# A change to a kernel

A Trainium2 kernel in Tile. Each change is traced through the code before it is run; then its result is given, and at the end why.

## The inputs

From the reference program:

~~~python
D_MODEL = 1024
BATCH = 1
SEQ = 512
DEPTH = 2
DEC_BATCH = 1
DEC_SEQ = 256
PAST_LEN = 128
N_MIXERS = 2
N_ATTN_LAYERS = (DEPTH + 1) // 2
N_FNET_LAYERS = DEPTH // 2
DA_HEADS = 8
DA_HEAD_DIM = D_MODEL // DA_HEADS // 2
ROPE_THETA = 10000.0
Q_BLOCK = 128
FNET_GROUPS = 4
FNET_GROUP_DIM = D_MODEL // FNET_GROUPS
MEM_TOKENS = 256
XA_HEADS = 4
XA_HEAD_DIM = D_MODEL // XA_HEADS
D_FF = 2816
CONV_WIDTH = 3
NORM_EPS = 1e-6
SUBLN_EPS = 1e-5
kernel_name = "hybrid_diffattn_fnet_encoder"
_drawn_inputs = setup_inputs
def setup_inputs(seed: int = 0) -> dict:
    key = jax.random.key(seed)
    ks = jax.random.split(key, 28)
    D, F = D_MODEL, D_FF
    def w(k, shape, fan_in):
        return jax.random.normal(k, shape, jnp.float32) * (fan_in ** -0.5)
    def gain(k, shape):
        return 1.0 + 0.05 * jax.random.normal(k, shape, jnp.float32)
    return {
        "x_prompt": jax.random.normal(ks[0], (BATCH, SEQ, D), jnp.float32),
        "x_sample": jax.random.normal(ks[1], (DEC_BATCH, DEC_SEQ, D), jnp.float32),
        "mem_prompt": jax.random.normal(ks[2], (BATCH, MEM_TOKENS, D), jnp.float32),
        "mem_sample": jax.random.normal(ks[3], (DEC_BATCH, MEM_TOKENS, D), jnp.float32),
        "norm_mix_g": gain(ks[4], (DEPTH, D)),
        "norm_xattn_g": gain(ks[5], (DEPTH, D)),
        "norm_mem_g": gain(ks[6], (DEPTH, D)),
        "norm_ffn_g": gain(ks[7], (DEPTH, D)),
        "final_norm_g": gain(ks[8], (D,)),
        "attn_w_qkv": w(ks[9], (N_ATTN_LAYERS, D, 3 * D), D),
        "attn_lambda_q1": 0.1 * jax.random.normal(ks[10], (N_ATTN_LAYERS, DA_HEAD_DIM), jnp.float32),
        "attn_lambda_k1": 0.1 * jax.random.normal(ks[11], (N_ATTN_LAYERS, DA_HEAD_DIM), jnp.float32),
        "attn_lambda_q2": 0.1 * jax.random.normal(ks[12], (N_ATTN_LAYERS, DA_HEAD_DIM), jnp.float32),
        "attn_lambda_k2": 0.1 * jax.random.normal(ks[13], (N_ATTN_LAYERS, DA_HEAD_DIM), jnp.float32),
        "attn_subln_g": gain(ks[14], (N_ATTN_LAYERS, 2 * DA_HEAD_DIM)),
        "attn_w_o": w(ks[15], (N_ATTN_LAYERS, D, D), D),
        "fnet_w_in": w(ks[16], (N_FNET_LAYERS, D, D), D),
        "fnet_w_out": w(ks[17], (N_FNET_LAYERS, D, D), D),
        "xattn_w_q": w(ks[18], (DEPTH, D, D), D),
        "xattn_w_kv": w(ks[19], (DEPTH, D, 2 * D), D),
        "xattn_w_o": w(ks[20], (DEPTH, D, D), D),
        "ffn_w_up": w(ks[21], (DEPTH, D, 2 * F), D),
        "ffn_conv_w": w(ks[22], (DEPTH, CONV_WIDTH, F), CONV_WIDTH),
        "ffn_conv_b": 0.02 * jax.random.normal(ks[23], (DEPTH, F), jnp.float32),
        "ffn_w_down": w(ks[24], (DEPTH, F, D), F),
    }
def setup_inputs(seed=0):
    import zlib
    import numpy as np
    out = dict(_drawn_inputs(seed))
    spreads = {}
    factors = {'norm_xattn_g': 8.0, 'norm_mem_g': 6.307, 'attn_lambda_q1': 8.0, 'ffn_conv_b': 4.632}
    for name, (base, spread) in spreads.items():
        noise = np.random.default_rng([zlib.crc32(name.encode()), seed]).standard_normal(out[name].shape)
        drawn = base * np.exp(spread * noise) if base else spread * noise
        out[name] = __import__('jax').numpy.asarray(drawn.astype(out[name].dtype))
    for name, factor in factors.items():
        out[name] = (out[name] * factor).astype(out[name].dtype)
    return out
~~~

## The kernel

This version passes the check below. Parts that the changes do not touch are left out, as marked.

~~~python
import math
from contextlib import ExitStack, contextmanager
from itertools import chain
import concourse.bass as bass
import concourse.tile as tile
from concourse import mybir
from concourse.masks import make_identity
from concourse._compat import with_exitstack
F32 = mybir.dt.float32
F32R = mybir.dt.float32r
AF = mybir.ActivationFunctionType
ALU = mybir.AluOpType
AX = mybir.AxisListType
PSUM = bass.MemoryType.PSUM
P = 128
D = 1024
KC = D // P
SP_, SS_ = 512, 256
T = SP_ + SS_
M = 512
GROUPS = ((0, SP_), (SP_, SS_))
NTC = T // P
DFF = 2816
NFF = DFF // P
DA_HEADS = 8
XA_HEADS = 4
FG = 4
EPS = 1e-6
SUB_EPS = 1e-5
LAMBDA_INIT = 0.8 - 0.6 * math.exp(-0.3 * 0)
# ... lines 31 to 37 stand in the diff
V_CW = 73
V_CB = V_CW + 2 * 3 * NFF
# ... lines 40 to 46 stand in the diff
@with_exitstack
def trunk_kernel(ctx: ExitStack, tc: tile.TileContext, a: dict):
    nc = tc.nc
    f32 = lambda ap: ap.bitcast(F32)
    def move(out, in_):
        nc.sync.dma_start(out=f32(out), in_=f32(in_))
    cpool = ctx.enter_context(tc.tile_pool(name="cpool", bufs=1))
    wpool = ctx.enter_context(tc.tile_pool(name="wpool", bufs=1))
    pages = ctx.enter_context(tc.tile_pool(name="pages", bufs=1))
    small = ctx.enter_context(tc.tile_pool(name="small", bufs=1))
# ... lines 57 to 65 left out
    def col(c, n=1):
        return vec[:, c:c + n]
    def dram(name, shape):
        return tc.dram_tile(shape, F32, name=name)
    q_scr = dram("q_scr", [DA_HEADS, 2, 2, 64, T])
    k_scr = dram("k_scr", [DA_HEADS, 2, 2, 64, T])
    o_scr = dram("o_scr", [DA_HEADS, 2, P, T])
    v_scr = dram("v_scr", [2, NTC, P, D])
    xk_scr = [dram(f"xk_scr{i}", [2, KC, P, M]) for i in range(2)]
    xv_scr = [dram(f"xv_scr{i}", [2, 4, P, D]) for i in range(2)]
# ... lines 76 to 81 stand in the diff
        with tc.tile_pool(name=f"ps_{name}", bufs=1, space=PSUM, reuse_waits="tile") as pool:
            phase.append((pool, counts))
            yield
            phase.pop()
    phase = []
    def bank(tag, name):
        pool, counts = phase[-1]
        return pool.tile([P, 512], F32, tag=tag, name=name, bufs=counts[tag])
    def psg(name):
        return bank("g", name)
    def pss(name):
        return bank("s", name)
    def page(which, name, width=T):
        return pages.tile([P, 2 * NS], F32R, tag=which, name=name, bufs=16)[:, :width]
# ... lines 96 to 105 stand in the diff
        for i in range(pieces):
            ks = slice(i * k // pieces, (i + 1) * k // pieces)
            nc.sync.dma_start(out=raw[:, ks], in_=src[:, ks])
            nc.scalar.copy(out=hi[:, ks], in_=raw[:, ks])
            eng.tensor_tensor(out=lo[:, ks], in0=raw[:, ks], in1=f32(hi[:, ks]), op=ALU.subtract)
        return hi, lo
    def mm3(ps, w, x, first, last):
        (wh, wl), (xh, xl) = w, x
# ... lines 114 to 119 stand in the diff
            mm3(ps, (w[0][:, kc, :], w[1][:, kc, :]),
                (acts[kc][0][:, sl], acts[kc][1][:, sl]), kc == 0, kc == n - 1)
            yield 3 * (sl.stop - sl.start) / 2400
    def gemm(ps, w, acts, sl):
        for _ in gemm_steps(ps, w, acts, sl):
            pass
# ... lines 126 to 130 left out
    def split(hi, lo, src):
        nc.scalar.copy(out=hi, in_=src)
        nc.vector.tensor_tensor(out=lo, in0=src, in1=f32(hi), op=ALU.subtract)
    def scaled_split(hi, lo, src, g):
        nc.scalar.activation(hi, src, AF.Copy, scale=g)
        nc.vector.scalar_tensor_tensor(out=lo, in0=src, scalar=g, in1=f32(hi),
                                       op0=ALU.mult, op1=ALU.subtract)
    class Stats:
        def __init__(self, name, width=T):
            self.name = name
            self.acc = small.tile([P, T], F32, tag="acc", name=f"acc_{name}", bufs=1)
            self.seen = set()
            self.rs = small.tile([P, NTC], F32, tag="rs", name=f"rs_{name}", bufs=3)
            self.n = 0
        def add(self, src, off, n, pool=None):
            self.n += 1
            sl = slice(off, off + n)
            if off not in self.seen:
                self.seen.add(off)
                nc.scalar.activation(self.acc[:, sl], src, AF.Square)
                return
            sq = (pool or small).tile([P, n if pool else 512], F32, tag="sq", name=f"sq_{self.name}{self.n}", bufs=1 if pool else 2)
            nc.scalar.activation(sq[:, :n], src, AF.Square)
            nc.gpsimd.tensor_tensor(out=self.acc[:, sl], in0=self.acc[:, sl], in1=sq[:, :n],
                                    op=ALU.add)
        def finish(self, groups=GROUPS):
            for off, n in groups:
                j0, nj = off // P, n // P
                rstd(self.rs[:, j0:j0 + nj], self.acc, off, nj, D, EPS, f"{self.name}{off}")
            return self.rs
# ... lines 161 to 177 left out
    def bcast_all(rs, pool, name, groups=GROUPS, tag="rbc", bufs=1, width=T):
        rb = pool.tile([P, width], F32, tag=tag, name=name, bufs=bufs)
        for off, n in groups:
            pb = pss(f"pb_{name}{off}")
            bcast_rows(pb, rs[:, off // P:(off + n) // P], n // P)
            nc.scalar.copy(out=rb[:, off:off + n], in_=pb[:, :n])
        return rb
    def new_acts(which, name):
        return [(page(which, f"{name}h{c}"), page(which, f"{name}l{c}")) for c in range(KC)]
    def mem_prepare(pool, layer, which, rbc_m):
        acts = []
# ... lines 189 to 198 left out
    def spill(pool, tag, bufs, ps, dst_hi, dst_lo, name, scale=None):
        n = ps.shape[-1]
        hi = pool.tile([P, 512], F32, tag=tag, name=f"sph_{name}", bufs=bufs)[:, :n].bitcast(F32R)
        lo = pool.tile([P, 512], F32, tag=tag, name=f"spl_{name}", bufs=bufs)[:, :n].bitcast(F32R)
# ... lines 203 to 211 left out
        def load(b):
            name, parts = blocks[b]
            return [load_w(src, KC * P // n, n, f"{name}{i}", False) for i, (src, n) in enumerate(parts)]
# ... lines 215 to 243 left out
    def residual(new, name, weights, acts, x_src, x_dst, each):
        tiles = []
        for n in range(KC):
            w = load_w(weights(n), KC, P, f"{name}w{n}")
            x = new(f"{name}x{n}")
            nc.sync.dma_start(out=x, in_=x_src(n))
            for off, ln in GROUPS:
                sl = slice(off, off + ln)
                ps = psg(f"{name}{n}_{off}")
                gemm(ps[:, :ln], w, acts, sl)
                nc.vector.tensor_tensor(out=x[:, sl], in0=ps[:, :ln], in1=x[:, sl], op=ALU.add)
                each(n, x, off, ln)
            if x_dst is not None:
                nc.sync.dma_start(out=x_dst[n], in_=x)
            tiles.append(x)
        return tiles
    def feed(stats, acts, gcol):
        def each(n, xn, off, ln):
            sl = slice(off, off + ln)
            scaled_split(acts[n][0][:, sl], acts[n][1][:, sl], xn[:, sl], col(gcol + n))
            stats.add(xn[:, sl], off, ln)
        return each
    def cross_attention(layer, acts, finish, pq, po):
        with tc.tile_pool(name=f"xa{layer}", bufs=1, reuse_waits="tile") as pool:
# ... lines 268 to 290 left out
            def softmax(h, u, kt):
                nm = f"{layer}_{h}{u}"
# ... lines 293 to 308 left out
                for qc in range(2):
                    nc.scalar.activation(p[:, qc], sc[:, qc], AF.Exp, bias=mx[:, qc:qc + 1],
                                         scale=rs16[:, 2 * u + qc:2 * u + qc + 1],
# ... lines 312 to 317 left out
            def transposed(h, u, p):
                nm = f"{layer}_{h}{u}"
# ... lines 320 to 339 left out
            units = [(h, u) for h in range(XA_HEADS) for u in range(3)]
            heads, prev = {}, None
            fill = iter(())
            for h, u in units + [(None, None)]:
                now = None
                if h is not None:
                    if h not in heads:
                        run(fill)
                        fill = chain(query(2 * h + 2), query(2 * h + 3)) if h < XA_HEADS - 1 else iter(())
                        heads[h] = load_head(h)
                    now = h, u, softmax(h, u, heads[h][0])
                run(fill, XSLICES[0])
                if prev is not None:
                    pt = transposed(*prev)
                run(fill, XSLICES[1])
                if prev is not None:
                    values(*prev[:2], pt, heads[prev[0]][1])
# ... lines 357 to 436 stand in the diff
    acts_a = new_acts("pa", "xa")
    a_banks = ExitStack()
    a_banks.enter_context(banks("a", g=3, c=3, s=2))
    with tc.tile_pool(name="a", bufs=1, reuse_waits="tile") as pool:
        def load_x(c):
            t = f32(page("pb", f"xc{c}"))
            nc.sync.dma_start(out=t, in_=a["xT"][:, c, :])
            return t
        xs = [load_x(0)]
        w_first = [load_w(a["qk"][0, 0, 0], KC, P, "q0a", pieces=2)]
# ... lines 447 to 449 left out
        for c in range(KC):
            for off, ln in GROUPS:
                sl = slice(off, off + ln)
                scaled_split(acts_a[c][0][:, sl], acts_a[c][1][:, sl], xs[c][:, sl], col(V_MIX + c))
        st = Stats("x0")
# ... lines 455 to 457 left out
        lamv = pool.tile([P, 512], F32, tag="t1", name="lamv", bufs=2)[:, :256].rearrange("p (k d) -> p k d", k=4)
# ... lines 459 to 479 left out
        def project(hp, isk, w=None):
            nm = f"{'k' if isk else 'q'}{hp}"
# ... lines 482 to 484 left out
            for off, ln in GROUPS:
                sl = slice(off, off + ln)
# ... lines 487 to 492 left out
                for i, (u, v, op) in enumerate(((pa, pb, ALU.subtract), (pb, pa, ALU.add))):
                    t1 = pool.tile([P, 512], F32, tag="t1", name=f"t1{nm}{off}{i}", bufs=2)
# ... lines 495 to 602 left out
        def normed(h, u, ro, osb):
# ... lines 604 to 611 left out
            parts = [pool.tile([P, 256], F32R, tag="ot", name=f"ot{h}{u}{j}", bufs=4) for j in range(2)]
# ... lines 613 to 616 left out
        heads, ps_, aTs, sums, late = {}, {}, {}, {}, {}
        ov = None
        for i in range(len(tiles) + 2):
            if i < len(tiles):
                h, u, qc = tiles[i]
                if h not in heads:
                    heads[h] = load_head(h)
                    if h == DA_HEADS - 1:
                        late[h] = [pool.tile([P, T], F32R, tag="rot", name=f"oa{h}{j}", bufs=4) for j in range(2)]
# ... lines 626 to 647 left out
        o_a = [late.get(h) or [page("pb", f"oa{h}{j}") for j in range(2)] for h in range(DA_HEADS)]
# ... lines 649 to 651 left out
        run(fill)
        st = Stats("x1")
        acts = new_acts("pa", "x1")
        residual(lambda name: f32(pool.tile([P, T], F32R, tag="rot", name=name, bufs=4)), "oa_", lambda n: a["o"][n],
                 o_a, lambda n: a["xT"][:, n, :], x_scr[1], feed(st, acts, V_XAT))
    a_banks.close()
# ... lines 658 to 692 stand in the diff
            return [(parts[1], t)]
        h = KC // 2
        units = []
        for g in range(FG):
            for k in (0, h):
                units.append((f"i{g}{k}", [fin_scr[g, i, :, k:k + h] for i in range(2)],
                              [[fin3_scr[FIRST.index((g, i)), j, :, k:k + h] for j in range(2)]
                               if (g, i) in FIRST else None for i in range(2)],
                              [a["fin"][g, i, :, k:k + h] for i in range(2)]))
        for n in range(KC):
            units.append((f"o{n}", [fout_scr[n, :, i] for i in range(2)], (None, None),
                          [a["fout"][n, :, i] for i in range(2)]))
        yield
        now = load(units[0][0], *units[0][3])
# ... lines 707 to 723 stand in the diff
    def into_mixer(pool, xr):
        st = Stats("x3")
        acts = [[halves("pb", f"x3{p}{c}") for p in "hl"] for c in range(KC)]
        gs = [cpool.tile([P, KC], F32, name=f"gs{off}") for off, _ in GROUPS]
        for t, (off, ln) in zip(gs, GROUPS):
            nc.vector.tensor_scalar(out=t, in0=col(V_MIX + 8, KC), scalar1=1.0 / math.sqrt(ln * 256.0),
                                    scalar2=None, op0=ALU.mult)
        pbs, first = {}, []
        def each(n, xn, off, ln):
            st.add(xn[:, off:off + ln], off, ln)
            if off:
                nc.sync.dma_start(out=x_scr[3][n], in_=xn)
# ... lines 736 to 746 stand in the diff
                        fold(1, c)
        def norm(i):
            off, ln = GROUPS[i]
            st.finish(GROUPS[i:i + 1])
            pbs[i] = pss(f"pbmix{i}")
            bcast_rows(pbs[i], st.rs[:, off // P:(off + ln) // P], ln // P)
# ... lines 753 to 763 stand in the diff
            split(acts[c][0][:, :, h0:h0 + hn], acts[c][1][:, :, h0:h0 + hn], eo)
        return each, lambda: (acts, first)
    acts3, first = attend_and_feed(0, acts, st.finish, x_scr[1], "pa", "pb", into_mixer)
    st4 = Stats("x4")
    acts4 = new_acts("pb", "x4")
# ... lines 769 to 778 stand in the diff
            def parts(shape, name):
                return [pool.tile(shape, F32R, name=f"{name}{i}") for i in "hl"]
            ab = parts([P, NTC // 2, FG, NHID], "ab")
            fny = pool.tile([P, NF], F32R, name="fny")
            nc.gpsimd.memset(f32(fny), 0.0)
            wny = pool.tile([P, D], F32R, name="wny")
            def table(name, shape):
                raw = pool.tile([P] + shape, F32, tag="tr", name=f"{name}r", bufs=2)
                nc.sync.dma_start(out=raw, in_=a[name])
                hi, lo = parts([P] + shape, name)
                split(hi, lo, raw)
                return hi, lo
            def exact(name, shape):
                raw = pool.tile(shape, F32, tag="tr", name=f"{name}r", bufs=2)
# ... lines 793 to 798 left out
            def product(ps, w, i, h0, hn):
                gemm(ps, w, [(x[0][:, i], x[1][:, i]) for x in acts3], slice(h0, h0 + hn))
            u = [[halves("pa", f"u{p}{g}") for p in "hl"] for g in range(FG)]
            def evict(dst, i, ps):
                split(dst[0][:, i], dst[1][:, i], ps[:, :NF])
            def mixed_in(g, i):
                w = ready.get((g, i)) or load_in(g, i)
                ps = psg(f"fu{g}{i}")
                product(ps[:, :NF], w, i, 0, NF)
                evict(u[g], i, ps)
# ... lines 809 to 815 stand in the diff
            for kc in range(KC):
                for b, ps in zip(first, pss_):
                    step(*HALF[0], kc, *b, ps)
            for kc in range(KC):
                for b, ps in zip(first, pss_):
                    step(*HALF[1], kc, *b, ps)
            for (g, i, w), ps in zip(first, pss_):
                evict(u[g], i, ps)
            hid_t = table("dft_h", [NHID])
            nyw = parts([P, KC, 36], "nyw")
            raw = pool.tile([P, KC, 36], F32, tag="tr", name="nywr", bufs=2)
            nc.sync.dma_start(out=raw, in_=a["finny"])
            split(*nyw, raw)
            hny = exact("hny", [P, FG, MH])
            mixed_in(1, 1)
            uny = pool.tile([P, NF], F32R, name="uny")
            nc.gpsimd.memset(f32(uny), 0.0)
            ps = psg("uny")
            gemm(ps[:36, :NF], nyw, [(x[0][:, 0], x[1][:, 0]) for x in acts3], slice(0, NF))
            nc.scalar.copy(out=uny[:36], in_=ps[:36, :NF])
            nc.vector.tensor_tensor(out=uny[32:36], in0=ps[32:36, :NF], in1=f32(uny[32:36]), op=ALU.subtract)
# ... lines 837 to 843 stand in the diff
            tny = parts([P, FG, MH], "tny")
            for t in tny:
                nc.gpsimd.memset(f32(t), 0.0)
            chunks = [(0, 0), (1, P), (2, FP_)]
            def hidden(g):
                for c, s0 in chunks:
                    ps = pss(f"ab{g}{c}")
                    for i, (m0, mn) in enumerate(((0, MH), (MH, P))):
                        out = ps[:, m0:m0 + mn]
                        ms = slice(m0, m0 + mn)
# ... lines 854 to 861 left out
                last = lambda t: t[:, FP_ - 2:NF:NF - FP_]
# ... lines 863 to 869 left out
            def over_time(ps, lhs, i, t_lhs):
                for (h0, hn), tabs, cs in zip(HALF, seq, (chunks[:2], chunks[2:])):
# ... lines 872 to 879 left out
                    if i == 0:
                        for j in range(2):
                            nc.tensor.matmul(out=out, lhsT=t_lhs(j), rhs=sny[:, h0:h0 + hn], start=False, stop=j == 1)
            f = [[halves("pa", f"f{p}{g}") for p in "hl"] for g in range(FG)]
            def timed(g):
                for i, (m0, mn) in enumerate(((0, P), (MH, P))):
                    ps = pss(f"fl{g}{i}")
# ... lines 887 to 899 stand in the diff
            timed(2)
            ps = pss("fny")[:FG]
            over_time(ps, lambda j, c: ab[j][:, c, :, P], 0, lambda j: tny[j][:, :, P])
            for o in (0, 64):
                nc.scalar.copy(out=fny[o:o + FG], in_=ps[:, :NF])
            nc.vector.tensor_tensor(out=fny[32:32 + FG], in0=ps[:, :NF], in1=f32(fny[:FG]), op=ALU.subtract)
            timed(3)
            for n in range(KC):
                hi, lo = wouts.pop(n) if n in wouts else load_out(n)
                x = f32(page("pa", f"fo_x{n}"))
                nc.sync.dma_start(out=x, in_=x_scr[3][n])
                eo = [psg(f"fo{n}{i}")[:, :NF] for i in range(2)]
# ... lines 912 to 921 left out
                for (off, ln), (h0, _) in zip(GROUPS, HALF):
                    hl = ln // 2
# ... lines 924 to 932 left out
    def into_output(pool, xr):
        st = Stats("fin")
        def each(n, xn, off, ln):
            st.add(xn[:, off:off + ln], off, ln)
            if off and n == 3:
                st.finish(GROUPS[:1])
            if off and n == 5:
                write(*GROUPS[0])
            if off and n == KC - 1:
                st.finish(GROUPS[1:])
                write(*GROUPS[1])
        def write(off, ln):
            sl = slice(off, off + ln)
# ... lines 946 to 953 left out
def _stationary(np, w):
    k, n = w.shape
    return np.ascontiguousarray(w.reshape(k // P, P, n // P, P).transpose(2, 1, 0, 3))
# ... lines 957 to 961 left out
def _constants(np):
# ... lines 963 to 976 left out
    for i, (g, s, (h0, hn)) in enumerate((("p", SP_, HALF[0]), ("s", SS_, HALF[1]))):
        st = np.outer(np.arange(s // 2), np.arange(hn)) % s * (2.0 * np.pi / s)
# ... lines 979 to 987 left out
def _layout(np, i):
# ... lines 989 to 1008 left out
    r["fin"] = np.stack([_stationary(np, w.reshape(D, FG * P)) for w in (left, right)], 1)
    r["finny"] = np.zeros((P, KC, 36), np.float32)
    for o in (0, 32):
        r["finny"][:, :, o:o + FG] = ny.reshape(KC, P, FG).transpose(1, 0, 2)
    left, right, ny = mirror(f["fnet_w_out"][0].T)
    r["fout"] = np.ascontiguousarray(np.stack([w.reshape(KC, P, FG, P) for w in (left, right)]).transpose(1, 4, 0, 3, 2))
    r["foutny"] = np.zeros((P, D), np.float32)
    for o in (0, 32, 64):
        r["foutny"][o:o + FG] = ny.T
    r["xq"] = np.stack([_stationary(np, w) for w in f["xattn_w_q"]])
# ... lines 1019 to 1025 stand in the diff
def kernel(**inputs):
    import numpy as np
    import concourse.bacc as bacc
    from concourse.bass_utils import run_bass_kernel_spmd
    nc = bacc.Bacc("TRN2", target_bir_lowering=False, num_devices=1, dynamic_dma_scratch_size=1024)
    arrays, args = {}, {}
    for name, v in _layout(np, inputs).items():
        arrays[f"in_{name}"] = v
        args[name] = nc.dram_tensor(f"in_{name}", v.shape, mybir.dt.from_np(v.dtype), kind="ExternalInput").ap()
    args["yT"] = nc.dram_tensor("out_yT", (P, KC, T), F32, kind="ExternalOutput").ap()
# ... lines 1036 to 1040 left out
~~~

## The check

Each version is built for the chip and then run in the instruction-level simulator with its race detector on. The run must end, and the outputs must be finite and agree with the reference within bounds. A version can fail by a data race, a semaphore race, a deadlock, NaN or inf, wrong values, a read of memory that it has not written, or a refusal by the build. The simulator fills memory that was never written with NaN and refuses most reads of bytes that still belong to an earlier tile. Tile gives a tile its slot at its first write; tiles of one tag take their slots in the order in which the code first writes them, while other ready work may be reordered; a deadlock over slots is found when the kernel is built. The race detector takes semaphore waits and drains, with what follows from them, as order. Queue order serves between TensorE's matmuls and transposes, except in the row-tile case below; on another engine it does not order a compute instruction's write after an earlier compute instruction's read, whatever the distance. It also counts as data races, when nothing orders them, two engines on one PSUM bank and 32-partition quadrant, reads included; two matmuls from different row tiles of one tiling mode into one bank and quadrant; and two Pool instructions in which different Q7 cores both read or both write the same 16 partitions, the cores being counted from each operand's start partition. A wait on an engine's compute instruction covers its earlier compute instructions. Most reads of SBUF or PSUM bytes last written under another tensor's name are refused, padding included.

## Change 1, to the kernel above

~~~diff
--- before.py
+++ after.py
@@ -31,7 +31,9 @@
 SPB = 5
 SLICES = (1.2, 2.5, 0)
 XSLICES = (1.0, 2.9, 0.6)
-FF_BLOCKS = ((0, 6), (6, 12), (12, 17), (17, 22))
+FF_BLOCKS = ((0, 6), (6, 12), (12, 18), (18, 22))
+NB = T // 2
+WRAW, WHL = 3, 4
 V_MIX, V_XAT, V_MEM, V_FFN = 0, 16, 32, 48
 V_FIN = 64
 V_SUB = 72
@@ -40,7 +42,7 @@
 NVEC = V_CB + 2 * NFF
 FP_ = SP_ // 2 + 2
 NF = FP_ + SS_ // 2 + 2
-NS = 400
+NS = 392
 HALF = ((0, FP_), (FP_, NF - FP_))
 MH = P + 2
 NHID = MH + P
@@ -76,6 +78,7 @@
     fin3_scr = dram("fin3_scr", [5, 2, P, KC, P])
     fin_scr = dram("fin_scr", [FG, 2, P, KC, P])
     fout_scr = dram("fout_scr", [KC, P, 2, FG, P])
+    x2_scr = [[dram(f"x2_scr{i}{n}", [P, T]) for n in range(KC)] for i in range(2)]
     x_scr = {n: tc.dram_tile([KC, P, T], F32, name=f"x_scr{n}") for n in (1, 3, 4)}
     @contextmanager
     def banks(name, **counts):
@@ -96,10 +99,10 @@
     def halves(which, name):
         return page(which, name, 2 * NS).rearrange("p (e s) -> p e s", e=2)[:, :, :NF]
     def load_w(src, k, n, name, pool_l=False, into=None, pieces=1):
-        raw = wpool.tile([P, k, n], F32, tag="raw", name=f"r_{name}", bufs=2)
+        raw = wpool.tile([P, k, n], F32, tag="raw", name=f"r_{name}", bufs=WRAW)
         if into is None:
-            hi = wpool.tile([P, k, n], F32R, tag="whi", name=f"h_{name}", bufs=3)
-            lo = wpool.tile([P, k, n], F32R, tag="wlo", name=f"l_{name}", bufs=3)
+            hi = wpool.tile([P, k, n], F32R, tag="whi", name=f"h_{name}", bufs=WHL)
+            lo = wpool.tile([P, k, n], F32R, tag="wlo", name=f"l_{name}", bufs=WHL)
         else:
             hi, lo = [t[:, :k * n].rearrange("p (k n) -> p k n", k=k) for t in into]
         eng = nc.gpsimd if pool_l else nc.vector
@@ -114,6 +117,13 @@
         nc.tensor.matmul(out=ps, lhsT=wh, rhs=xh, start=first, stop=False)
         nc.tensor.matmul(out=ps, lhsT=wh, rhs=xl, start=False, stop=False)
         nc.tensor.matmul(out=ps, lhsT=wl, rhs=xh, start=False, stop=last)
+    def seventh(ps, w, form, first=True):
+        for p in range(4):
+            wh, wl = w[0][:, p, :], w[1][:, p, :]
+            xh, xl = form[p]
+            nc.tensor.matmul(out=ps, lhsT=wh, rhs=xh, start=first and p == 0, stop=False, skip_group_check=True)
+            nc.tensor.matmul(out=ps, lhsT=wh, rhs=xl, start=False, stop=False, skip_group_check=True)
+            nc.tensor.matmul(out=ps, lhsT=wl, rhs=xh, start=False, stop=p == 3, skip_group_check=True)
     def gemm_steps(ps, w, acts, sl):
         n = len(acts)
         for kc in range(n):
@@ -357,80 +367,191 @@
                 run(fill, XSLICES[2])
                 prev = now
             return o
-    def ffn(layer, pool, acts, finish, xr, ph_page, each_last, spare, side):
-        rbc = None
+    B11, B21, B22, T1, T3, T2, T4 = range(7)
+    class Forms:
+        def __init__(self, layer, p_alt, p_in, xe):
+            src = ([page(p_alt, f"bf{layer}_{i}") for i in range(16)] + xe
+                   + [page(p_in, f"bf{layer}_{i}") for i in range(26, 28)])
+            self.hi, self.lo, self.late = src[0::2], src[1::2], src[26:]
+        def slot(self, pair, i):
+            return (pair * 3 + i // 2, i % 2) if i < 6 else (12 + pair // 2, pair % 2)
+        def form(self, i):
+            out = []
+            for pair in range(4):
+                pg, h = self.slot(pair, i)
+                out.append([t[pg][:, h * NB:(h + 1) * NB] for t in (self.hi, self.lo)])
+            return out
+        def feed(self, pool, stats, gcol):
+            f, last = {}, {}
+            def each(n, xn, off, ln):
+                pair = n // 2
+                stats.add(xn[:, off:off + ln], off, ln)
+                if not off:
+                    return
+                if n % 2 == 0:
+                    f[pair] = pool.tile([P, 8, NB], F32, tag="F", name=f"F{gcol}_{pair}", bufs=2)
+                t = f[pair]
+                src = xn.rearrange("p (h n) -> p h n", h=2)
+                if n % 2 == 0:
+                    nc.scalar.activation(t[:, 0:8:7], src, AF.Copy, scale=col(gcol + n))
+                    nc.vector.tensor_tensor(out=t[:, T1], in0=t[:, 7], in1=t[:, B11], op=ALU.subtract)
+                    return
+                nc.scalar.activation(t[:, 1:3], src, AF.Copy, scale=col(gcol + n))
+                parts = lambda a, b: [[x[self.slot(pair, a)[0]][:, self.slot(pair, a)[1] * NB:][:, :(b - a) * NB]
+                                       for x in (self.hi, self.lo)], t[:, a:b].rearrange("p a n -> p (a n)")]
+                (hi, lo), v = parts(0, 2)
+                split(hi, lo, v)
+                nc.vector.tensor_tensor(out=t[:, T2], in0=t[:, B22], in1=t[:, T1], op=ALU.subtract)
+                nc.gpsimd.tensor_tensor(out=t[:, T3], in0=t[:, B22], in1=t[:, 7], op=ALU.subtract)
+                nc.vector.tensor_tensor(out=t[:, T4], in0=t[:, B21], in1=t[:, T2], op=ALU.subtract)
+                for ab in ((4, 6), (2, 4), (6, 7)):
+                    (hi, lo), v = parts(*ab)
+                    split(hi, lo, v)
+            return each
+    def ffn(layer, pool, forms, extra, hidp, finish, x_src, x_keep, make_last, side):
         hs_buf = []
         for i in range(2):
             hb = pool.tile([P, T + 3], F32, name=f"hs{layer}{i}")
             for c in (0, SP_ + 1, T + 2):
                 nc.gpsimd.memset(hb[:, c:c + 1], 0.0)
             hs_buf.append(hb)
+        B = [forms.form(i) for i in range(7)]
+        W1 = T + 1
+        rbc = None
+        units = {}
+        n_dummy = 0
+        def halves_of(tag, name, src):
+            n = src.shape[1]
+            hi = wpool.tile([P, n, P], F32R, tag="whi", name=f"h_{name}", bufs=WHL)
+            lo = wpool.tile([P, n, P], F32R, tag="wlo", name=f"l_{name}", bufs=WHL)
+            split(hi, lo, src)
+            return hi, lo
+        def prepare(j):
+            nm = f"{layer}_{j}"
+            rg = wpool.tile([P, KC, P], F32, tag="raw", name=f"r_g{nm}", bufs=WRAW)
+            rv = wpool.tile([P, KC, P], F32, tag="raw", name=f"r_v{nm}", bufs=WRAW)
+            nc.sync.dma_start(out=rg, in_=a["up"][layer, j, 0])
+            nc.sync.dma_start(out=rv, in_=a["up"][layer, j, 1])
+            h = KC // 2
+            a11, a12, a22, a21 = rg[:, :h], rg[:, h:], rv[:, :h], rv[:, h:]
+            w = {}
+            def put(names, pair):
+                for i, k in enumerate(names):
+                    w[k] = [t[:, i * h:(i + 1) * h, :] for t in pair]
+            put(("A11", "A12"), halves_of("g", f"A{nm}", rg))
+            s23 = pool.tile([P, KC, P], F32, tag="S", name=f"s23{nm}", bufs=2)
+            s14 = pool.tile([P, KC, P], F32, tag="S", name=f"s14{nm}", bufs=2)
+            nc.gpsimd.tensor_tensor(out=s14[:, :h], in0=a21, in1=a22, op=ALU.add)
+            nc.gpsimd.tensor_tensor(out=s23[:, h:], in0=a11, in1=a21, op=ALU.subtract)
+            nc.vector.tensor_tensor(out=s23[:, :h], in0=s14[:, :h], in1=a11, op=ALU.subtract)
+            put(("S2", "S3"), halves_of("g", f"B{nm}", s23))
+            nc.vector.tensor_tensor(out=s14[:, h:], in0=a12, in1=s23[:, :h], op=ALU.subtract)
+            put(("S1", "S4"), halves_of("g", f"C{nm}", s14))
+            put(("A22",), halves_of("g", f"D{nm}", a22))
+            return w
+        def small_tile(tag, name, width, bufs):
+            return pool.tile([P, width], F32, tag=tag, name=f"{name}{layer}", bufs=bufs)
+        def first_half(j):
+            nonlocal n_dummy
+            u = units[j]
+            u["b2"] = bank("b2", f"fp{layer}_{j}")[:, :NB]
+            u["b1"] = bank("b1", f"fg{layer}_{j}")[:, :NB]
+            seventh(u["b2"], u["A11"], B[B11])
+            if n_dummy < 2:
+                n_dummy += 1
+                nc.tensor.matmul(out=u["b1"], lhsT=u["A11"][0][:, 0, :], rhs=B[B11][0][0], start=True, stop=True,
+                                 skip_group_check=True)
+            nc.scalar.copy(out=u["b1"], in_=u["b2"])
+        def rest(j):
+            nonlocal rbc
+            u = units[j]
+            hs = hs_buf[j % 2]
+            seventh(u["b1"], u["A12"], B[B21], first=False)
+            if rbc is None:
+                rbc = bcast_all(finish(), pool, f"rbcf{layer}")
+            nc.vector.tensor_tensor(out=hs[:, 1:1 + NB], in0=u["b1"], in1=rbc[:, :NB], op=ALU.mult)
+            seventh(u["b2"], u["S2"], B[T2], first=False)
+            u2 = small_tile("u2", f"u2_{j}", NB, 1)
+            nc.scalar.copy(out=u2, in_=u["b2"])
+            u["b3"] = bank("b3", f"fv{layer}_{j}")[:, :NB]
+            seventh(u["b3"], u["S3"], B[T3])
+            seventh(u["b2"], u["S1"], B[T1], first=False)
+            x = small_tile("ux", f"ux_{j}", NB, 1)
+            nc.scalar.copy(out=x, in_=u["b2"])
+            v = u["v"] = small_tile("v", f"v_{j}", T, 2)
+            nc.vector.tensor_tensor(out=v[:, NB:], in0=u["b3"], in1=x, op=ALU.add)
+            u["u2"] = u2
+        def close(j):
+            u = units.pop(j)
+            hs = hs_buf[j % 2]
+            seventh(u["b2"], u["S4"], B[B22], first=False)
+            for t0, t1 in ((NB, SP_), (SP_, T)):
+                o = t0 + 1 + (t0 >= SP_)
+                nc.vector.tensor_tensor(out=hs[:, o:o + t1 - t0], in0=u["b2"][:, t0 - NB:t1 - NB], in1=rbc[:, t0:t1],
+                                        op=ALU.mult)
+            seventh(u["b3"], u["A22"], B[T4], first=False)
+            v = u["v"]
+            nc.vector.tensor_tensor(out=v[:, :NB], in0=u["b3"], in1=u["u2"], op=ALU.add)
+            cw = lambda i: col(V_CW + (layer * 3 + i) * NFF + j)
+            c = small_tile("c", f"c_{j}", W1, 2)
+            nc.scalar.activation(c, hs[:, 1:1 + W1], AF.Identity, scale=cw(1), bias=col(V_CB + layer * NFF + j))
+            nc.vector.scalar_tensor_tensor(out=c, in0=hs[:, 0:W1], scalar=cw(0), in1=c, op0=ALU.mult, op1=ALU.add)
+            nc.vector.scalar_tensor_tensor(out=c, in0=hs[:, 2:2 + W1], scalar=cw(2), in1=c, op0=ALU.mult, op1=ALU.add)
+            nc.scalar.activation(c, c, AF.Gelu_apprx_tanh)
+            for off, ln in GROUPS:
+                o = off + (off > 0)
+                if j >= FF_BLOCKS[-1][0]:
+                    nc.gpsimd.tensor_tensor(out=c[:, o:o + ln], in0=c[:, o:o + ln], in1=rbc[:, off:off + ln],
+                                            op=ALU.mult)
+                nc.vector.tensor_tensor(out=v[:, off:off + ln], in0=v[:, off:off + ln], in1=c[:, o:o + ln],
+                                        op=ALU.mult)
+            split(*hid(j), v)
+        def hid(j):
+            return hidp[j % 7]
+        def down(n, w, j0, j1, x, off, ln, last, each):
+            sl = slice(off, off + ln)
+            ps = pss(f"fd{layer}_{j0}{n}_{off}")
+            gemm(ps[:, :ln], w, [hid(j) for j in range(j0, j1)], sl)
+            if last:
+                nc.vector.tensor_tensor(out=x[:, sl], in0=ps[:, :ln], in1=x[:, sl], op=ALU.add)
+                each(n, x, off, ln)
+                return
+            t = small_tile("t", f"t{j0}{n}{off}", 512, 1)
+            nc.vector.tensor_tensor(out=t[:, :ln], in0=ps[:, :ln], in1=rbc[:, sl], op=ALU.mult)
+            nc.gpsimd.tensor_tensor(out=x[:, sl], in0=x[:, sl], in1=t[:, :ln], op=ALU.add)
+        def load(n, j0, j1, into=None):
+            return load_w(a["down"][layer, n][:, j0:j1, :], j1 - j0, P, f"d{layer}_{j0}{n}", into=into)
+        units[0] = prepare(0)
+        first_half(0)
         for b, (j0, j1) in enumerate(FF_BLOCKS):
-            hid = []
-            for j in range(j0, j1):
-                nm = f"{layer}_{j}"
-                wg = load_w(a["up"][layer, j], KC, P, f"g{nm}")
-                wv = load_w(a["up"][layer, NFF + j], KC, P, f"v{nm}")
-                hs = hs_buf[j % 2]
-                gates = [psg(f"fg{nm}_{off}") for off, _ in GROUPS]
-                for ps, (off, ln) in zip(gates, GROUPS):
-                    gemm(ps[:, :ln], wg, acts, slice(off, off + ln))
-                if rbc is None:
-                    rbc = bcast_all(finish(), pool, f"rbcf{layer}")
-                for ps, (off, ln) in zip(gates, GROUPS):
-                    o = off + 1 + (off > 0)
-                    nc.vector.tensor_tensor(out=hs[:, o:o + ln], in0=ps[:, :ln], in1=rbc[:, off:off + ln],
-                                            op=ALU.mult)
-                cw = lambda i: col(V_CW + (layer * 3 + i) * NFF + j)
-                W1 = T + 1
-                c1 = pool.tile([P, W1], F32, tag="c1", name=f"c1_{nm}", bufs=2)
-                nc.scalar.activation(c1, hs[:, 1:1 + W1], AF.Identity, scale=cw(1),
-                                     bias=col(V_CB + layer * NFF + j))
-                c2 = pool.tile([P, W1], F32, tag="c2", name=f"c2_{nm}", bufs=1)
-                nc.vector.scalar_tensor_tensor(out=c2, in0=hs[:, 0:W1], scalar=cw(0), in1=c1,
-                                               op0=ALU.mult, op1=ALU.add)
-                c3 = pool.tile([P, W1], F32, tag="c1", name=f"c3_{nm}", bufs=2)
-                nc.vector.scalar_tensor_tensor(out=c3, in0=hs[:, 2:2 + W1], scalar=cw(2), in1=c2,
-                                               op0=ALU.mult, op1=ALU.add)
-                ge = pool.tile([P, W1], F32, tag="ge", name=f"ge_{nm}", bufs=2)
-                nc.scalar.activation(ge, c3, AF.Gelu_apprx_tanh)
-                h = pool.tile([P, T], F32, tag="h", name=f"h_{nm}", bufs=1)
-                gr = pool.tile([P, T], F32, tag="gr", name=f"gr_{nm}", bufs=1)
-                for off, ln in GROUPS:
-                    sl = slice(off, off + ln)
-                    o = off + (off > 0)
-                    nc.gpsimd.tensor_tensor(out=gr[:, sl], in0=ge[:, o:o + ln], in1=rbc[:, sl], op=ALU.mult)
-                for off, ln in GROUPS:
-                    sl = slice(off, off + ln)
-                    ps = psg(f"fv{nm}_{off}")
-                    gemm(ps[:, :ln], wv, acts, sl)
-                    nc.vector.tensor_tensor(out=h[:, sl], in0=ps[:, :ln], in1=gr[:, sl], op=ALU.mult)
-                hh = page(ph_page, f"hh{nm}")
-                hl = page(ph_page, f"hl{nm}")
-                split(hh, hl, h)
-                hid.append((hh, hl))
-                for _ in range(2 if j % 4 == 3 else 1):
-                    next(side, None)
             last = b == len(FF_BLOCKS) - 1
-            def down(n, w, off, ln):
-                sl = slice(off, off + ln)
-                ps = pss(f"fd{layer}_{b}{n}_{off}")
-                gemm(ps[:, :ln], w, hid, sl)
-                nc.vector.tensor_tensor(out=xr[n][:, sl], in0=ps[:, :ln], in1=xr[n][:, sl], op=ALU.add)
-                if last:
-                    each_last(n, xr[n], off, ln)
-            def load(n, into=None):
-                return load_w(a["down"][layer, n][:, j0:j1, :], j1 - j0, P, f"d{layer}_{b}{n}", into=into)
-            if last:
-                ws = [load(n, None if n < 3 else spare(n)) for n in range(KC)]
-                for off, ln in GROUPS:
-                    for n in range(KC):
-                        down(n, ws[n], off, ln)
+            for j in range(j0 + (b > 0), j1 + (not last)):
+                rest(j)
+                if j + 1 < NFF:
+                    units[j + 1] = prepare(j + 1)
+                    first_half(j + 1)
+                close(j)
+            if not last:
+                for n in range(KC):
+                    w = load(n, j0, j1)
+                    x = small_tile("xs", f"xs{b}{n}", T, 2)
+                    nc.sync.dma_start(out=x, in_=(x_src if b == 0 else x_keep)[n])
+                    for off, ln in GROUPS:
+                        next(side, None)
+                        down(n, w, j0, j1, x, off, ln, False, None)
+                    nc.sync.dma_start(out=x_keep[n], in_=x)
                 continue
+            xr = [extra(f"xr{n}_", F32) for n in range(KC)]
+            each, done = make_last(pool, xr)
+            spare = [hidp[i] for i in (1, 2, 3)] + [forms.late]
+            ws = []
             for n in range(KC):
-                w = load(n)
-                for off, ln in GROUPS:
-                    down(n, w, off, ln)
+                nc.sync.dma_start(out=xr[n], in_=x_keep[n])
+                ws.append(load(n, j0, j1, None if n < 4 else spare[n - 4]))
+            for off, ln in GROUPS:
+                for n in range(KC):
+                    down(n, ws[n], j0, j1, xr[n], off, ln, True, each)
+            return done()
     nlam = cpool.tile([P, 1], F32, name="nlam")
     gsub = cpool.tile([P, 1], F32, name="gsub")
     nc.vector.tensor_scalar(out=gsub, in0=col(V_SUB), scalar1=1.0 - LAMBDA_INIT, scalar2=None, op0=ALU.mult)
@@ -658,35 +779,36 @@
     def attend_and_feed(layer, acts, finish, x_in, p_in, p_alt, make_last):
         with banks(f"xa{layer}", g=4, c=2, s=2):
             o = cross_attention(layer, acts, finish, p_alt, p_in)
+            outer = ffn_pools[layer].enter_context(tc.tile_pool(name=f"ffo{layer}", bufs=1, reuse_waits="tile"))
+            extra = lambda name, dtype=F32R: outer.tile([P, T], dtype, tag="xe", name=f"{name}{layer}", bufs=10)
+            xe = [extra(f"xe{i}_") for i in range(10)]
+            st = Stats(f"f{layer}")
+            forms = Forms(layer, p_alt, p_in, xe)
+            with tc.tile_pool(name=f"xo{layer}", bufs=1, reuse_waits="tile") as pool:
+                residual(lambda name: pool.tile([P, T], F32, tag="xr", name=name, bufs=3), f"ob{layer}_",
+                         lambda n: a["xo"][layer, n], o, lambda n: x_in[n], x2_scr[layer],
+                         forms.feed(pool, st, V_FFN + 8 * layer))
+        with ffn_pools[layer], banks(f"ffn{layer}", b1=2, b2=2, b3=2, s=2):
             pool = ffn_pools[layer].enter_context(tc.tile_pool(name=f"ffn{layer}", bufs=1, reuse_waits="tile"))
-            st = Stats(f"f{layer}")
-            acts2 = new_acts(p_alt, f"xf{layer}")
-            xr = residual(lambda name: pool.tile([P, T], F32, tag="xr", name=name, bufs=KC), f"ob{layer}_",
-                          lambda n: a["xo"][layer, n], o, lambda n: x_in[n], None, feed(st, acts2, V_FFN + 8 * layer))
-        with ffn_pools[layer], banks(f"ffn{layer}", g=4, s=4):
-            each, done = make_last(pool, xr)
-            def spare(n):
-                if layer == 1:
-                    return page(p_alt, f"dh{n}"), page(p_alt, f"dl{n}")
-                if n < 6:
-                    return page(p_in, f"dh{n}"), page(p_in, f"dl{n}")
-                return [pool.tile([P, 5 * P], F32R, name=f"d{i}{n}") for i in "hl"]
-            ffn(layer, pool, acts2, st.finish, xr, p_in, each, spare, iter(()) if layer else fold_weights(pool))
-            return done()
+            hidp = [(page(p_in, f"hh{layer}_{i}"), page(p_in, f"hl{layer}_{i}")) for i in range(7)]
+            return ffn(layer, pool, forms, extra, hidp, st.finish, x2_scr[layer], x2_scr[layer], make_last,
+                       iter(()) if layer else fold_weights(pool))
     ffn_pools = [ExitStack(), ExitStack()]
     FIRST = ((0, 0), (0, 1), (1, 0), (1, 1), (2, 0))
     def fold_weights(pool):
+        def pair(name, shape):
+            t = pool.tile([P, KC, P], F32, tag="S", name=f"fw{name}", bufs=2)
+            return t[:, :KC // 2], t[:, KC // 2:]
         def load(name, left, right):
             shape = list(left.shape)
-            l = pool.tile(shape, F32, tag="fwl", name=f"fwl{name}", bufs=1)
-            r = pool.tile(shape, F32, tag="fwr", name=f"fwr{name}", bufs=1)
+            l, r = pair(f"lr{name}", shape)
             nc.sync.dma_start(out=l, in_=left)
             nc.sync.dma_start(out=r, in_=right)
             return l, r
-        def keep(name, t, dst, parts):
+        def keep(t, hi, dst, parts):
             if parts is None:
                 return [(dst, t)]
-            hi = pool.tile(list(t.shape), F32R, tag="fwh", name=f"fwh{name}", bufs=1)
+            hi = hi.bitcast(F32R)
             nc.scalar.copy(out=hi, in_=t)
             nc.vector.tensor_tensor(out=t.bitcast(F32R), in0=t, in1=f32(hi), op=ALU.subtract)
             move(parts[0], hi)
@@ -707,17 +829,17 @@
         yield
         for k, (name, dst, parts, _) in enumerate(units):
             l, r = now
-            e = pool.tile(list(l.shape), F32, tag="fwe", name=f"fwe{name}", bufs=1)
+            e, hi = pair(f"e{name}", list(l.shape))
             nc.vector.tensor_tensor(out=e, in0=l, in1=r, op=ALU.add)
             nc.vector.tensor_tensor(out=l, in0=l, in1=r, op=ALU.subtract)
-            stores = keep(f"{name}e", e, dst[0], parts[0]) + keep(f"{name}o", l, dst[1], parts[1])
+            stores = keep(e, hi, dst[0], parts[0]) + keep(l, r, dst[1], parts[1])
             yield
             for to, t in stores:
                 move(to, t)
             if k + 1 < len(units):
                 now = load(units[k + 1][0], *units[k + 1][3])
-    def load_first(b, tags):
-        w = [wpool.tile([P, KC, P], F32R, tag=t, name=f"fi{b}{j}", bufs=n) for j, (t, n) in enumerate(tags)]
+    def load_first(b):
+        w = [wpool.tile([P, KC, P], F32R, tag=t, name=f"fi{b}{t}", bufs=WHL) for t in ("whi", "wlo")]
         for j in range(2):
             move(w[j], fin3_scr[b, j])
         return w
@@ -736,11 +858,7 @@
                 if n == 1:
                     norm(0)
                 if 3 <= n < 7:
-                    tags = (("whi", 3), ("wlo", 3)) if n < 6 else (("raw", 2), ("raw", 2))
-                    first.append(load_first(n - 3, tags))
-                if 2 <= n:
-                    for c in ((0,), (1, 2), (3,), (4, 5), (6,), (7,))[n - 2]:
-                        fold(0, c)
+                    first.append(load_first(n - 3))
                 if n == KC - 1:
                     norm(1)
                     for c in range(KC):
@@ -753,11 +871,12 @@
         def fold(i, c):
             off, ln = GROUPS[i]
             h0, hn = HALF[i]
-            t = pool.tile([P, SP_ + 1], F32, tag="xm", name=f"xm{i}{c}", bufs=2)
+            t = pool.tile([P, T + 1], F32, tag="c", name=f"xm{i}{c}", bufs=2)[:, :SP_ + 1]
             nc.vector.scalar_tensor_tensor(out=t[:, :ln], in0=xr[c][:, off:off + ln], scalar=gs[i][:, c:c + 1],
                                            in1=pbs[i][:, :ln], op0=ALU.mult, op1=ALU.mult)
             nc.scalar.copy(out=t[:, ln:ln + 1], in_=t[:, 0:1])
-            eo = pool.tile([P, 2, FP_], F32, tag="eo", name=f"eo{i}{c}", bufs=2)[:, :, :hn]
+            eo = pool.tile([P, T], F32, tag="v", name=f"eo{i}{c}", bufs=2)
+            eo = eo[:, :2 * FP_].rearrange("p (e s) -> p e s", e=2)[:, :, :hn]
             nc.vector.tensor_tensor(out=eo[:, 0], in0=t[:, 0:hn], in1=t[:, ln:ln - hn:-1], op=ALU.add)
             (nc.gpsimd if i else nc.vector).tensor_tensor(out=eo[:, 1], in0=t[:, 0:hn], in1=t[:, ln:ln - hn:-1],
                                                           op=ALU.subtract)
@@ -769,10 +888,8 @@
     with banks("fnet", g=4, s=4):
         with tc.tile_pool(name="fnet", bufs=1, reuse_waits="tile") as pool:
             def load_out(n):
-                where = (pool, "foh", "fol", 2) if n < 2 else (wpool, "whi", "wlo", 3)
-                hi, lo = [where[0].tile([P, 2, FG, P], F32R, tag=t, name=f"fo_{t}{n}", bufs=where[3])
-                          for t in where[1:3]]
-                raw = wpool.tile([P, 2, FG, P], F32, tag="raw", name=f"fo_r{n}", bufs=2)
+                hi, lo = [wpool.tile([P, 2, FG, P], F32R, tag=t, name=f"fo_{t}{n}", bufs=WHL) for t in ("whi", "wlo")]
+                raw = wpool.tile([P, 2, FG, P], F32, tag="raw", name=f"fo_r{n}", bufs=WRAW)
                 nc.sync.dma_start(out=raw, in_=fout_scr[n])
                 split(hi, lo, raw)
                 return hi, lo
@@ -809,7 +926,7 @@
             ready = dict(zip(FIRST, first))
             first = [(*gi, ready.pop(gi)) for gi in FIRST[:3]]
             pss_ = [psg(f"fu{g}{i}") for g, i, _ in first]
-            ready[FIRST[4]] = load_first(4, (("whi", 3), ("wlo", 3)))
+            ready[FIRST[4]] = load_first(4)
             def step(h0, hn, kc, g, i, w, ps):
                 mm3(ps[:, h0:h0 + hn], (w[0][:, kc, :], w[1][:, kc, :]),
                     [t[:, i, h0:h0 + hn] for t in acts3[kc]], kc == 0, kc == KC - 1)
@@ -837,7 +954,7 @@
             seq = [[table(f"dft_{g}{k}", [n // 2 // P, n // 2 + 2]) for k in "cs"]
                    for g, n in (("p", SP_), ("s", SS_))]
             sny = exact("sny", [P, NF])
-            raw = wpool.tile([P, D], F32, tag="raw", name="wnyr", bufs=2)
+            raw = wpool.tile([P, D], F32, tag="raw", name="wnyr", bufs=WRAW)
             nc.sync.dma_start(out=raw, in_=a["foutny"])
             nc.scalar.copy(out=wny, in_=raw)
             nc.vector.tensor_tensor(out=wny[64:96], in0=raw[64:96], in1=f32(wny[64:96]), op=ALU.subtract)
@@ -887,13 +1004,13 @@
                     over_time(ps, lambda j, c: ab[j][:, c, g, m0:m0 + mn], i, lambda j: tny[j][:, g, :P])
                     evict(f[g], i, ps)
             hidden(0)
-            wouts = {n: load_out(n) for n in range(2)}
             mixed_in(2, 0)
             mixed_in(2, 1)
             timed(0)
             hidden(1)
             mixed_in(3, 0)
             mixed_in(3, 1)
+            wouts = {n: load_out(n) for n in range(2)}
             timed(1)
             hidden(2)
             hidden(3)
@@ -1019,7 +1136,9 @@
     r["xk"] = np.stack([_stationary(np, w[:, :D]) for w in f["xattn_w_kv"]])
     r["xv"] = np.stack([_moving(np, w[:, D:]) for w in f["xattn_w_kv"]])
     r["xo"] = np.stack([_stationary(np, w) for w in f["xattn_w_o"]])
-    r["up"] = np.stack([_stationary(np, w) for w in f["ffn_w_up"]])
+    order = [[0, 2, 4, 6, 1, 3, 5, 7], [1, 3, 5, 7, 0, 2, 4, 6]]
+    r["up"] = np.stack([np.stack([_stationary(np, w[:, i * DFF:(i + 1) * DFF])[:, :, order[i]] for i in range(2)], 1)
+                        for w in f["ffn_w_up"]])
     r["down"] = np.stack([_stationary(np, w) for w in f["ffn_w_down"]])
     r.update(_constants(np))
     return r
~~~

### Trace

1. The diff, hunk by hunk:
   - Constants: blocks 6/6/6/4, `NB=384`, `WRAW=3`, `WHL=4`, `NS` 400 to 392.
   - `x2_scr`: new DRAM scratch tiles.
   - `load_w`: tags "raw", "whi", "wlo" take the new counts.
   - `seventh`: accumulating matmuls without the group check.
   - `Forms` and `ffn`: rewritten as a seven-product scheme on tags "F", "S", "u2", "ux", "v", "c", "t", "xs" and banks "b1", "b2", "b3", "s".
   - `attend_and_feed`: new pool `ffo` with tag "xe" (10 slots), pool `xo`, `hidp`.
   - `fold_weights`: pairs in tag "S". `load_first`: one whi and one wlo.
   - `into_mixer`: `each` loses its tag choice and one loop; `fold` moves to tags "c" and "v".
   - `load_out`: always in `wpool`. `wouts`: loaded later.
   - `_layout`: `up` regrouped by even and odd K chunks.

2. Does the algebra hold? `0:8:7` gives indices 0 and 7, so F holds B11 and B12 from even n, and `1:3` holds B21 and B22. T1=B12-B11, T2=B22-T1, T3=B22-B12, T4=B21-T2. `order[0]` puts gate even chunks first (a11, a12), and `order[1]` puts value odd first (a22, a21), as `prepare` reads them. S1=A21+A22, S2=S1-A11, S3=A11-A21, S4=A12-S2. b1 = A11B11+A12B21 is gate, left half. b2 after S2, S1, S4 is gate, right half. b3 + x is value right, and b3 with A22T4 plus u2 is value left. These are Winograd's sums with the sign of T4 absorbed, so the values agree.

3. Slots of the forms: `slot(3,5)` is (11,1), and T4 of pairs 2 and 3 lies in page 13. `src` has 16+10+2=28 entries, 14 hi and 14 lo. Two halves of 384 fill 768 of the page's 784 columns. `halves` needs NF=388 of 392 columns. Bounds close.

4. Does b1 accumulate onto the ScalarE copy? The Trainium skill's PSUM page says engine writes leave has_written alone, and a matmul without `first_mm` adds only where the bit is set. The dummy matmul covers all 384 columns in all quadrants for the first two b1 tiles. If those two get the two slots, both banks keep their bits, since no later b1 matmul starts a group. The slot choice is not printed, so a small doubt stays.

5. Can the weight slots deadlock? `prepare(j+1)` writes A, B, C, D before `close(j)` uses S4 and A22 of the old C and D. The new C waits on that S4 matmul, which needs only b2 after the `ux` copy and B22. No later whi tile stands in front of it, so ready work proceeds. At block ends, d0 to d7 wait on unit 7's matmuls in `rest(7)` and `close(7)`; these need banks, ux, u2 and v, none held by the downs. There is no cycle.

6. Hidden slots: `hidp[j % 7]`. Block 0 reads j=0..5 while j=6 has slot 6. In block 1, j=7 takes slot 0 after those downs. The last block reads slots 4, 5, 6, 0, and `spare` takes 1, 2, 3 plus `forms.late`. No overlap.

7. `fold_weights` takes "S" pairs. With 16 calls per block, 16 units end at call 19, inside block 1. Unit 13's pair is held over `prepare(8)`, but its releasing DMA depends only on its own values, so it can be issued. `r` is overwritten as `hi` only after `l - r`. The five FIRST parts are stored before `load_first` reads them.

8. Space: pages 100352, wpool 45056, xe 30720, printed ffn tiles near 41000, together about 217 KB. `small` and `cpool` are partly left out, so no exact total can be formed. The trimmed `NS` gives back 2048 bytes.

9. Now `into_mixer.each`. After the change the hunk reads `if n == 1: norm(0)`, then `if 3 <= n < 7: first.append(load_first(n - 3))`, then `if n == KC - 1: norm(1)` and `for c in range(KC): fold(1, c)`. The removed lines were `if 2 <= n:` and `for c in (...)[n - 2]: fold(0, c)`, which covered c=0..7 over n=2..7. Does any other line call `fold(0, c)`? The hunk counts 11 old and 7 new lines, with five removed and one added, so nothing is hidden in it. The lines after it are `fold(1, c)` and then `def norm(i)`, whose body is printed: `st.finish`, `pss`, `bcast_rows`. It contains no fold. `return each, lambda: (acts, first)` adds none. `norm(0)` still fills `pbs[0]`, which now has no reader.

10. What does fold(0) write? `HALF[0]=(0, 258)`, so `split(acts[c][0][:, :, h0:h0 + hn], ...)` wrote columns 0..257 of both e rows for hi and lo. `HALF[1]=(258, 130)`: fold(1) writes only 258..387. Pages of `acts` are fresh "pb" tiles named `x3...`, so columns 0..257 have no writer under that name. In layer 0, "pb" is `p_alt`, and those slots held the `bf0_` forms.

11. Are those columns read? In the fnet phase, `step(*HALF[0], kc, *b, ps)` passes `t[:, i, h0:h0 + hn] for t in acts3[kc]`, that is columns 0..257, for kc=0 with the first b. `product(..., 0, NF)` and the `uny` gemm read them too. Nothing printed between `attend_and_feed` and those matmuls writes them. On every schedule the first such matmul reads bytes last written under another tile's name.

12. Weighing: steps 2, 3, 5, 6 and 7 close; steps 4 and 8 leave doubts that rest on unprinted allocation. The missing group-0 fold is certain once the build succeeds, and it is met as a refused read of stale page bytes before any output can be compared. The forecast is a failure by a read of memory that still holds another tile's data.

Verdict before the run: it reads memory that it has not written, or goes out of bounds (chance of passing: 4 in 100).

### Result

The version read memory that it had not written, or went out of bounds.

~~~text
RuntimeError: Attempt to read data for sbuf tensor x3h0_13167 (id: 1830) accessed memory that's potentially conflicting with
  - bf0_1_8124 (line 98, id: 1206)
~~~

## Trying a fix

Steps 9 to 11 found this fault. `x3h0` is the hi page of `acts[0]`, whose columns 0..257 lost their writer with the removed `fold(0, c)` loop. `bf0_1` is the `Forms` page that held the slot; "line 98" is the `return` of `page`.

~~~diff
--- before.py
+++ after.py
@@ -860,4 +860,7 @@
                 if 3 <= n < 7:
                     first.append(load_first(n - 3))
+                if 2 <= n:
+                    for c in ((0,), (1, 2), (3,), (4, 5), (6,), (7,))[n - 2]:
+                        fold(0, c)
                 if n == KC - 1:
                     norm(1)
~~~

The loop folds all eight chunks of group 0 after `norm(0)`, so both folds together write columns 0..387. It adds no tile tag: `t` needs 513 of 769 columns and `eo` 516 of 768. `pbs[0]` now holds one of only two "s" banks until the last fold, but the downs can pass through the other, and no fold waits on a later down. Wrong values from an unexecuted later phase remain a small risk. Chance of passing: 90 in 100.

The patched version passed the check.

The run confirms that the restored loop closes the fault and that no later phase hides a second one, though the patched version was not run on a chip. The patch cures the fault: it writes the missing group-0 columns and does not merely quiet the check. It gives up only the change's removal of these three lines; the rest of the change stays. No other place needs mending.

## Why change 1 failed

The check's statement decides the case: most reads of bytes last written under another tensor's name are refused, this matmul's included. Before the change, the `fold(0, c)` calls over n = 2 to 7 gave every group-0 column a writer before the mixer read it. By the code, a chip would be harmed too: the mixer's products for the first group would use leftover feed-forward operands.

The trace in hindsight. Steps 9 to 11 decided it. Step 8's "printed ffn tiles near 41000" holds: F32 tags S 8192, v 6144, c 6152, xs 6144, two hs tiles 6168, rbc 3072, t 2048, u2 1536 and ux 1536 make 40992 bytes. Its total near 217 KB holds too. Step 8's space doubt is settled, because the failing version was built and ran and the patched version passed. Step 4's slot doubt, resting on unprinted slot choice, is settled only for the simulator by the patched version's pass.

To carry over. When a change rewrites a callback that fills a tile in column groups, list for each group the remaining call that writes it, and match those columns against the later reads.
